# A change to a kernel

A Trainium2 kernel in Tile. Each change is traced through the code before it is run; then its result is given, and at the end why.

## The inputs

From the reference program:

~~~python
D_MODEL = 1024
BATCH = 1
SEQ = 256
DEPTH = 2
N_A_LAYERS = DEPTH // 2
N_B_LAYERS = DEPTH - N_A_LAYERS
N_META = 16
EPS = 1e-6
NEG_INF = -1e30
D_FF = 2816
GLA_HEADS = 4
GLA_DK = D_MODEL // 2 // GLA_HEADS
GLA_DV = D_MODEL // GLA_HEADS
GLA_QK = GLA_HEADS * GLA_DK
GLA_V = GLA_HEADS * GLA_DV
GLA_RANK = 16
GLA_TAU = 16.0
GLA_IN = 2 * GLA_QK + 2 * GLA_V + GLA_RANK
CHUNK = 64
N_Q_HEADS = 16
N_KV_HEADS = 4
HEAD_DIM = 64
GROUP = N_Q_HEADS // N_KV_HEADS
WINDOW = 128
ROT_DIM = HEAD_DIM // 4
ROPE_THETA = 500000.0
DEPTH_2 = 1
HG_HEADS = 4
HG_DK = 128
HG_DV = 128
HG_KEY_WIDTH = HG_HEADS * HG_DK
HG_WIDTH = HG_HEADS * HG_DV
HG_CHUNK = 64
MB_HEADS = 8
MB_DH = 64
MB_WIDTH = MB_HEADS * MB_DH
MB_BLOCK = 256
MB_TOPK = 3
MB_QCHUNK = 16
REL_BUCKETS = 32
REL_MAX_DIST = 128
N_GROUPS = 4
EXPERTS_PER_GROUP = 8
N_EXPERTS = N_GROUPS * EXPERTS_PER_GROUP
TOP_K = 2
EXPERT_HIDDEN = 512
MOE_BLOCK = 128
DN_ALPHA = (2.0 * DEPTH_2) ** 0.25
DN_BETA = (8.0 * DEPTH_2) ** -0.25
def setup_inputs(seed=0):
    out = dict(first_inputs(seed))
    for name, value in second_inputs(seed + 1).items():
        if name != "x":
            out[name + "_2"] = value
    return out
def setup_inputs(seed=0):
    import zlib
    import numpy as np
    out = dict(_drawn_inputs(seed))
    spreads = {}
    factors = {'gla_norm': 2.706,
     'kv_norm': 3.182,
     'swa_sinks': 8.0,
     'b_in_2': 8.0,
     'lb_logits_2': 7.995,
     'hg_norm_g_2': 3.565,
     'rel_bias_2': 3.22,
     'b_group_2': 38.335,
     'b_expert_2': 24.197,
     'ln2_b_2': 2.809}
    for name, (base, spread) in spreads.items():
        noise = np.random.default_rng([zlib.crc32(name.encode()), seed]).standard_normal(out[name].shape)
        drawn = base * np.exp(spread * noise) if base else spread * noise
        out[name] = __import__('jax').numpy.asarray(drawn.astype(out[name].dtype))
    for name, factor in factors.items():
        out[name] = (out[name] * factor).astype(out[name].dtype)
    return out
~~~

## The kernel

This version passes the check below. Parts that the changes do not touch are left out, as marked.

~~~python
import itertools
import math
from contextlib import ExitStack, contextmanager
import numpy as np
import concourse.bass as bass
import concourse.tile as tile
from concourse import mybir
F32 = mybir.dt.float32
F32R = mybir.dt.float32r
AF = mybir.ActivationFunctionType
ALU = mybir.AluOpType
AX = mybir.AxisListType.X
PSUM = bass.MemoryType.PSUM
P = 128
D = 1024
KT = D // P
NM = 16
S = 256
L = NM + S
DFF = 2816
NF = DFF // P
EPS = 1e-6
CH = 2048
HALF = 1024
NEG = -1e30
NE = 32
CAP = 64
ALPHA = 2.0 ** 0.25
CUTS = ((0, NM), (NM, P), (NM + P, P))
NATIVE = ((("gu", 1),), (("gu", 1),))
# ... lines 31 to 55 stand in the diff
    def __init__(self, raw, n):
        self.raw, self.n, self.parts = raw, n, {}
    def __call__(self, c, n):
        hi, lo = self.parts[c // HALF]
        c %= HALF
        return hi[:, c : c + n], lo[:, c : c + n]
class ExpertWeights:
    def __init__(self, net):
        self.net = net
        self.pieces = []
        for e in range(NE + 1):
            if e < NE:
# ... lines 68 to 88 stand in the diff
                kind, e, k = self.pieces[2 * n]
# ... lines 90 to 96 stand in the diff
            return k in FIRST
        return (kind, k) in NATIVE[e % 2]
    def splits(self, most=99, later=None):
        net = self.net
        while most and self.nsplit < len(self.pieces):
            i = self.nsplit
            if self.live >= (len(net.pairs) if i < len(self.pieces) - END else ROOM):
                return
            self.nsplit += 1
            if self.native(i):
                continue
            ring = net.pairs[net.half % len(net.pairs)]
            net.half += 1
            hi = ring.tile([P, HALF], F32R, tag="whi", name="whi")
            lo = ring.tile([P, HALF], F32R, tag="wlo", name="wlo")
            w = self.chunks[i // 2]
            src = w.raw[:, i % 2 * D : i % 2 * D + D]
            w.parts[i % 2] = (hi, lo)
            self.live += 1
            most -= 1
            if later is None:
                net.split(hi, lo, src)
                self.used(i)
            else:
                net.nc.scalar.copy(hi, src)
                later.append((i, lo, src, hi.bitcast(F32)))
    def low(self, i, lo, src, hi):
        self.net.TT(lo, src, hi, op=ALU.subtract)
        self.used(i)
    def used(self, i):
        self.left[i // 2] -= 1
        self.loads()
    def product(self, i, pss, xs, first, last, js=(0, 1)):
        mmul = self.net.mmul
        chunk = self.chunks[i // 2]
        if self.native(i):
            for j in js:
                c = i % 2 * D + j * 512
                wj = chunk.raw[:, c : c + 512]
                mmul(pss[j], xs.bitcast(F32), wj, start=first, stop=last)
            if 1 in js:
                self.used(i)
            return
        hi, lo = chunk.parts[i % 2]
        for part in (0, 1):
            for j in js:
                sl = slice(j * 512, j * 512 + 512)
                w = (hi, lo)[part][:, sl]
                mmul(pss[j], xs, w, start=first and not part, stop=last and part == 1)
        self.live -= 1 in js
class Feed:
    def __init__(self, net, ps, acc, T, gain, nxt, nT, ahead, split):
        self.net, self.T, self.nT, self.nxt, self.gain = net, T, nT, nxt, gain
# ... lines 150 to 153 left out
        net.mmul(pn, net.ones, acc, start=True, stop=False)
        net.mmul(pn, net.ones, last, start=False, stop=True)
# ... lines 156 to 168 left out
    def update(self, k):
        net, T = self.net, self.T
        if k:
            t = net.t(T)
            net.TT(t, net.y[:, k, :T], self.r, op=ALU.mult)
            self.add(k, t)
    def add(self, k, t):
        net, T = self.net, self.T
# ... lines 177 to 179 left out
        src = net.h[:, k, L - self.nT :]
# ... lines 181 to 183 left out
        net.act(hi, src, AF.Copy, scale=net.gains[:, self.nxt, k : k + 1])
        self.sq.append(net.square(src, self.nT))
    def low(self, k):
        net = self.net
        hi, lo = net.xh[:, k, : self.nT].bitcast(F32), net.xl[:, k, : self.nT]
        src = net.h[:, k, L - self.nT :]
# ... lines 190 to 193 left out
        net.stt(lo, src, g, hi, op0=ALU.mult, op1=ALU.subtract)
    def lead(self, get, ntile, x, T):
        net, ws = self.net, self.ahead
        pss = [net.mm()[:, :T] for _ in range(4)]
        pn = None if self.nxt is None else net.ax("ps_sum")[:, :T]
        def product(k, part):
            for i, j in ((0, 0), (1, 0)) if part == 0 else ((0, 1),):
                for m in range(4):
                    w = ws[m // 2]((k * 2 + m % 2) * P, P)[i]
# ... lines 203 to 209 left out
        for k in range(KT):
            self.update(k)
# ... lines 212 to 231 left out
        net.order.close()
        return pss
class Lead:
    def __init__(self, net, W, x, T):
        self.net, self.W, self.x, self.T, self.q = net, W, x, T, 0
    def step(self, q):
        net, T = self.net, self.T
        if not q:
            self.pss = [net.mm()[:, :T] for _ in range(4)]
            self.ws = [net.weights(self.W[c]) for c in range(2)]
        xq = (self.x[0][:, q, :T], self.x[1][:, q, :T])
        for m in range(4):
            w = self.ws[m // 2]((q * 2 + m % 2) * P, P)
            net.mm3(self.pss[m], w, xq, q == 0, q == KT - 1)
        self.q = q + 1
class Net:
    def __init__(self, nc, tc, A, ctx):
# ... lines 249 to 254 left out
        self.ordered = ctx.enter_context(ExitStack())
        pool = lambda name, bufs: ctx.enter_context(tc.tile_pool(name=name, bufs=bufs))
        self.const = pool("const", 1)
        self.raw = pool("raw", RAW)
        self.whl = pool("whl", WHL)
        self.yp = pool("yp", 1)
        self.xs = pool("xs", 1)
        self.xh = self.xs.tile([P, KT, L], F32R, tag="xh", name="xh")
        self.xl = self.xs.tile([P, KT, L], F32R, tag="xl", name="xl")
        self.pairs, self.half = [self.whl], 0
    @contextmanager
    def dense_pools(self):
        with ExitStack() as st:
            pool = lambda **k: st.enter_context(self.tc.tile_pool(**k))
            self.xp = pool(name="xp", bufs=1)
            self.h = self.xp.tile([P, KT, L], F32, name="h")
            self.tmp = pool(name="tmp", bufs=2)
            self.pmm = pool(name="pmm", bufs=5, space=PSUM)
            self.pax = pool(name="pax", bufs=3, space=PSUM)
            yield
    def consts(self, pool, names, temp=None):
        for k in names:
            ap = self.A[k]
            shape = list(ap.shape)
            if k.startswith("mask_b"):
                n = shape[1] * shape[2]
                raw = (temp or self.raw).tile([P, n if temp else CH], F32, tag="raw", name="raw_mask")[:, :n]
                self.nc.gpsimd.dma_start(raw, ap)
                t = pool.tile(shape, mybir.dt.uint8, name="c_" + k)
                self.V.tensor_copy(t, raw.rearrange("p (l t) -> p l t", t=P))
            else:
                t = pool.tile(shape, F32, name="c_" + k)
                self.nc.gpsimd.dma_start(t, ap)
            self.c[k] = t
    def mm(self, name="mm"):
        return self.pmm.tile([P, 512], F32, tag="mm", name=name)
    def ax(self, name="ax"):
        return self.pax.tile([P, 512], F32, tag="ax", name=name)
    def t(self, n, bufs=7):
        return self.tmp.tile([P, L], F32, tag="t", name="t", bufs=bufs)[:, :n]
    def work(self, n, tag):
        bufs = 1 if tag == "rstd" else 2
        return self.tmp.tile([P, L], F32, tag=tag, name=tag, bufs=bufs)[:, :n]
    def keep_warm(self, n, after=None, bank=None):
        x = self.ones if after is None else after[:, :P]
        ps = (bank or self.ax)("warm")[:, :P]
        for _ in range(n):
            self.mmul(ps, self.ones, x, start=True, stop=True)
    def ln_exp(self, after):
        with self.tc.issue_after(after.ins):
            self.nc.scalar.preload_act_table_set("natural_log_exp_and_others")
# ... lines 306 to 313 stand in the diff
    def split_hi(self, w, i):
        src = w.raw[:, i * HALF : i * HALF + HALF]
        hi = self.whl.tile([P, HALF], F32R, tag="whi", name="whi")
        lo = self.whl.tile([P, HALF], F32R, tag="wlo", name="wlo")
        self.nc.scalar.copy(hi, src)
        w.parts[i] = (hi, lo)
        return lambda: self.TT(lo, src, hi.bitcast(F32), op=ALU.subtract)
    def split_weights(self, w):
        with ExitStack() as st:
            if self.guard:
                self.guard[0] -= 1
                for ins in self.guard[1:]:
                    st.enter_context(self.tc.issue_after(ins.ins))
                if not self.guard[0]:
                    self.guard = None
            for i in range(2):
                if i not in w.parts:
                    self.split_hi(w, i)()
        return w
    def weights(self, ap):
        return self.split_weights(self.load(ap))
    def mm3(self, ps, w, x, start, stop):
        self.mmul(ps, w[0], x[0], start=start, stop=False)
        self.mmul(ps, w[0], x[1], start=False, stop=False)
        self.mmul(ps, w[1], x[0], start=False, stop=stop)
    def rstd(self, parts, T, n, eps_tile, tag="rstd"):
        ps = self.ax("ps_sum")[:, :T]
        for i, p in enumerate(parts):
            self.mmul(ps, self.ones, p, start=i == 0, stop=i == len(parts) - 1)
        return self.rstd_of(ps, T, n, eps_tile, tag)
    def rstd_of(self, ps, T, n, eps_tile, tag, then=None, use=None, guard=0):
        s, r0, w, a = (self.t(T) for _ in range(4))
        self.act(s, ps, AF.Ln, bias=eps_tile, scale=1.0 / n)
        first = self.act(r0, s, AF.Exp, scale=-0.5)
        self.V.tensor_scalar(
            w, ps, -0.5 / n, self.mhalf_eps[id(eps_tile)], op0=ALU.mult, op1=ALU.add
        )
        if then:
            then()
        self.TT(a, r0, r0, op=ALU.mult)
        if use:
            use(r0, None)
        self.TT(a, a, w, op=ALU.mult)
        if use:
            use(r0, a)
        r = self.work(T, tag)
        last = self.stt(r, a, 1.5, r0, op0=ALU.add, op1=ALU.mult)
        if guard:
            self.guard = [guard, first, last]
# ... lines 363 to 367 left out
    def add_sq(self, acc, src, T, first):
        if first:
            self.act(acc, src, AF.Square)
        else:
            sq = self.square(src, T)
            self.TT(acc, acc, sq, op=ALU.add)
# ... lines 374 to 376 left out
    def tiles(self, get, nk, ntile, x, T, evac, lead=False, first=None, then=None, early=False):
        ps = {}
        if self.feed:
            feed, self.feed = self.feed, None
            given = dict(enumerate(feed.ahead))
            ps = dict(enumerate(feed.lead(get, ntile, x, T)))
            if first:
                first()
# ... lines 385 to 392 left out
        def step(w, i, m, k):
# ... lines 394 to 397 left out
            if k == nk - 1:
                if first and m == 0:
                    first()
                evac(m, ps[m])
        c = fed
        if lead:
            ws = [get(0), get(1)]
            for k in range(nk):
                for m in range(4):
                    step(ws[m // 2], m % 2, m, k)
# ... lines 408 to 410 left out
        for c in range(c, ntile // 2):
            w = w or given.get(c) or get(c)
            now, w = w, None
            if c + 1 < ntile // 2 and early:
                w = get(c + 1)
# ... lines 416 to 423 left out
    def linear_tok(self, W, x, evac):
        pss = [self.mm("pt0"), self.mm("pt1")]
        for c in range(2):
            w = self.weights(W[c])
# ... lines 428 to 439 left out
        src = self.h[:, k, L - T :]
# ... lines 441 to 445 left out
        self.act(hi, src, AF.Copy, scale=g)
        self.stt(lo, src, g, hi.bitcast(F32), op0=ALU.mult, op1=ALU.subtract)
    def sum_sq(self, T):
        acc = self.work(T, "acc")
        for k in range(KT):
            self.add_sq(acc, self.h[:, k, L - T :], T, k == 0)
        return acc
# ... lines 453 to 460 left out
    def out_proj(self, W, nk, x, T, j, half, nxt, nT, ahead, lead=None, chunks=None):
        acc = self.work(T, "acc")
        def evac(m, ps):
            self.add_sq(acc, ps, T, m == 0)
# ... lines 465 to 467 left out
        chunks = chunks or {}
        def weight(m, q):
            c, i = divmod(m * nk + q, 16) if nk > KT else (m // 2, q * 2 + m % 2)
            if c not in chunks:
                chunks[c] = self.weights(W[c])
            return chunks[c](i * P, P)
        def step(ps, m, q):
            xq = (x[0][:, q, :T], x[1][:, q, :T])
            self.mm3(ps, weight(m, q), xq, q == 0, q == nk - 1)
        first = 4 if lead else 0
        if lead:
            while lead.q < nk:
# ... lines 480 to 482 left out
        for m in range(first, KT - 1):
# ... lines 484 to 488 left out
        ahead = [self.load(w) for w in ahead]
# ... lines 490 to 493 left out
        self.order = ExitStack()
        self.order.enter_context(order)
        ps = self.mm()[:, :T]
        cuts = (0, 6, 14, 22) if nk > KT else (0, 2, 4, 8)
        split = lambda: [self.split_hi(ahead[c], i) for c, i in itertools.islice(todo, 1)]
# ... lines 499 to 504 left out
        self.feed = Feed(self, ps, acc, T, gain, nxt, nT, ahead, split)
    def ffn(self, T, layer, which, nxt, nT, ahead, r=None, between=None):
# ... lines 507 to 510 left out
        R = [r]
        def first():
            R[0] = self.rstd_h(T) if r is None else r
        with self.tc.tile_pool(name="ffn", bufs=1) as fp:
# ... lines 515 to 531 left out
            def get(c):
                if idx == 0 and c < 2:
                    return self.split_weights(self.early[c])
                return self.weights(A["w_ffn_in"][idx, c])
            W, chunks = A["w_ffn_out"][idx], {}
            def then():
                chunks[0] = self.weights(W[0])
            args = dict(lead=True, first=first, then=then, early=EARLY)
            self.linear(get, KT, 2 * NF, x, T, evac, **args)
# ... lines 541 to 543 left out
            self.out_proj(W, NF, f, T, j0 + 1, True, nxt, nT, ahead, chunks=chunks)
# ... lines 545 to 554 left out
    def gla(self):
# ... lines 556 to 558 left out
        R = []
        with self.tc.tile_pool(name="gla", bufs=1) as gp:
            sr = gp.tile([P, 8, T], F32, name="sr")
            for hd in range(4):
# ... lines 563 to 572 left out
                get = lambda c: self.weights(A["gla_w_in"][2 * hd + c])
                first = (lambda: R.append(self.rstd_h(T))) if hd == 0 else None
                self.linear(get, KT, 4, x, T, evac, lead=hd == 0, first=first)
# ... lines 576 to 582 left out
            get = lambda c: self.weights(A["gla_w_in"][8 + c])
            self.linear(get, KT, 8, x, T, evac_r)
# ... lines 585 to 591 left out
    def gla_decay(self, gp, x, r):
        T = L
        wlr = self.raw.tile([P, CH], F32, tag="raw", name="wlr")[:, : KT * NM]
# ... lines 595 to 607 left out
        for n, (t0, tn) in enumerate(CUTS):
# ... lines 609 to 616 left out
            gk.append(g)
        return gk
    def gla_head(self, gp, hd, q, k, vM, vA, gk, ot):
# ... lines 620 to 636 left out
        for n, (src, c) in enumerate(((bA, 1), (bB, 2), (bB, 3))):
            ex(qd[:, L + n * P : L + n * P + P], src, c, 1.0)
        ex(kd[:, :NM], b[:, :NM], 0, -1.0)
        for n, (src, c) in enumerate(((bA, 1), (bA, 2), (bB, 3))):
# ... lines 641 to 644 left out
        mult = dict(op0=ALU.mult, op1=ALU.mult)
# ... lines 646 to 653 left out
        pm = self.ax("pm")[:NM, :T]
# ... lines 655 to 660 left out
        at, am = w(3 * P, "gat"), w(T, "gam")[:NM]
        self.nc.gpsimd.memset(at, 0.0)
# ... lines 663 to 665 left out
        V.copy_predicated(
            three(at), self.c["mask_b1"].broadcast_to([P, 2, P]), three(pa[:, : 3 * P])
        )
        V.copy_predicated(am[:, :NM], msk[:NM, :NM], pm[:, :NM])
        self.nc.scalar.copy(at[:, P : 2 * P], pa[:, P : 2 * P])
        self.nc.scalar.copy(am[:, NM:], pm[:, NM:])
        sqs, pos = [], []
        for j in range(2):
# ... lines 674 to 676 left out
            mmul(po[:, NM:], vA[:, 0, vs], at[:, : 2 * P], start=False, stop=False)
            mmul(po[:, NM + P :], vA[:, 1, vs], at[:, 2 * P :], start=False, stop=True)
            sqs.append(self.square(po, T))
            pos.append(po)
# ... lines 681 to 684 left out
    def turned(self, r, T, cos, sin):
        out = []
        for tag, table in (("cosr", cos), ("sinr", sin)):
            out.append(self.blk.tile([P, L], F32, tag=tag, name=tag)[:, :T])
            self.TT(out[-1], table, r, op=ALU.mult)
        return out
    def rope(self, dsts, src, T, tables):
        ps = self.ax("ps_rope")[:, :T]
        ab = [self.t(T) for _ in range(2)]
        for x, table in zip(ab, tables):
# ... lines 695 to 700 left out
    def shared_kv(self):
# ... lines 702 to 706 left out
        R = []
# ... lines 708 to 715 left out
        get = lambda c: self.weights(self.A["w_kv"][c])
        tables = []
        def first():
            R.append(self.rstd_h(T))
            tables.extend(self.turned(R[0], T, self.c["cos"], self.c["sin"]))
        self.linear(get, KT, 4, (self.xh, self.xl), T, evac, lead=True, first=first)
        return R[0]
    def swa(self):
        nc, A, T = self.nc, self.A, S
        x = (self.xh, self.xl)
        with self.tc.tile_pool(name="swa", bufs=1) as sp:
# ... lines 727 to 736 left out
            get = lambda c: self.weights(A["swa_w_q"][c])
            tables = []
            def first():
                r = self.rstd_h(T)
                tables.extend(self.turned(r, T, self.c["cos_q"], self.c["sin_q"]))
            tiles = self.tiles(get, KT, 8, x, T, evac, lead=True, first=first)
# ... lines 743 to 745 left out
            for p2 in range(2):
                for u, (n, jj) in enumerate(units):
                    pend.append((p2, n, jj, self.swa_scores(sp, q, p2, n, jj)))
# ... lines 749 to 757 left out
    def swa_scores(self, sp, q, p2, n, jj):
# ... lines 759 to 762 left out
        neg, den, es, mx = (st[:, i] for i in range(4))
        for j in range(2):
# ... lines 765 to 774 left out
            for z in range(2):
                hd = (2 * p2 + z) * 4 + jj * 2 + j
                c = 2 * z + j
                self.V.tensor_tensor_reduce(
# ... lines 779 to 785 left out
                    accum_out=mx[:, c : c + 1],
                )
        self.V.tensor_scalar(neg, mx, -1.0, None, op0=ALU.mult)
# ... lines 789 to 791 left out
        self.TT(two(es), sinks, two(mx), op=ALU.subtract)
# ... lines 793 to 836 left out
    def first_block(self):
        with self.tc.tile_pool(name="blk1", bufs=1) as self.blk:
# ... lines 839 to 867 left out
    def router(self):
        w, (g, b) = self.c["w_router"], (self.c["ln1_f"][:, i] for i in range(2))
        raw = self.raw.tile([P, CH], F32, tag="raw", name="bw")
        bw = raw[:, : KT * 36].rearrange("p (k e) -> p k e", k=KT)
        part = raw[:, KT * 36 : KT * 36 + 36]
# ... lines 873 to 878 left out
    def rel_bias_tiles(self, temp):
# ... lines 880 to 891 left out
        wr = self.attc.tile([P, CH], F32, name="wr")
        src = bass.AP(scr.tensor, scr.offset, [[1, P], [384, 8], [1, 256]])
# ... lines 894 to 918 left out
    def mixers(self, right):
# ... lines 920 to 926 left out
        mix, mix2 = (self.tc.tile_pool(name=name, bufs=1) for name in ("mix", "mix2"))
        with mix as mp, ExitStack() as early:
            logs = early.enter_context(mix2)
# ... lines 930 to 939 left out
            def silu(dst, src, b):
                s = self.t(T)
                marks.append(act(s, src, AF.Sigmoid, bias=b))
# ... lines 943 to 961 left out
            def lin(m0, m1, lead=False):
                get = lambda c: self.weights(A["w_in_2"][m0 // 2 + c])
                ev = lambda m, ps: evac(m0 + m, ps)
                self.linear(get, KT, m1 - m0, x, T, ev, lead)
# ... lines 966 to 985 left out
            ap = right.enter_context(self.tc.tile_pool(name="att", bufs=1, side="right"))
            at = ap.tile([P, 4, 3, P], F32, name="hat")
            nc.gpsimd.memset(at, 0.0)
            self.hgrn_scores(ap, at, 0, q, k, lfh, lfl)
            tok(vi, 0)
            self.hgrn_scores(ap, at, 1, q, k, lfh, lfl)
# ... lines 992 to 1001 left out
            self.hgrn_out(at, vi, sg, ho, oah, oal)
            right.close()
            raw2 = self.tc.tile_pool(name="raw2", bufs=RAW2, side="right")
            self.raw2 = self.ctx.enter_context(raw2)
            ch, cl = t_([KT, T], "ch", F32R, "qk"), t_([KT, T], "cl", F32R, "vv")
            for c in range(4):
                wg = self.weights(A["w_in_2"][14 + c])
                w = self.weights(A["w_proj"][c])
# ... lines 1010 to 1030 left out
            early.close()
            whl2 = self.tc.tile_pool(name="whl2", bufs=1, side="right", reuse_waits="tile")
            self.pairs = [self.whl] + [self.ctx.enter_context(whl2)] + [self.whl] * (WHL - 1)
# ... lines 1034 to 1045 left out
            for c in range(2):
                w = self.weights(A["w_out_2"][c])
# ... lines 1048 to 1054 left out
            ws = [self.weights(A["w_out_2"][c]) for c in (2, 3)]
            for n, j in ((0, 0), (0, 1), (1, 0), (1, 1)):
                for kk in range(4, KT):
                    product(ws[kk // 2 - 2], n, kk, (j,))
            self.expert_weights = ExpertWeights(self)
            self.expert_weights.splits(2)
            ET = mybir.EngineType
            engines = {ET.PE, ET.Activation, ET.DVE}
            self.ordered.enter_context(self.tc.manual_schedule(engines=engines))
            rt = self.tc.tile_pool(name="rt", bufs=1, side="right")
            self.rt_stack = self.ctx.enter_context(ExitStack())
            self.rt = self.rt_stack.enter_context(rt)
            return self.layer_norm_logits(z, ln1, t_([D], "xn", tag="vv"))
    def hgrn_scores(self, mp, at, hp, q, k, lfh, lfl):
# ... lines 1069 to 1072 left out
        for lv in range(9):
# ... lines 1074 to 1095 left out
            if lv == 0:
# ... lines 1097 to 1102 left out
                self.nc.scalar.copy(at[:, hs, 1], pv)
# ... lines 1104 to 1119 left out
            for i in range(2):
                V.copy_predicated(at[:, 2 * hp + i, 0:3:2], mask, pv[:, i])
    def hgrn_out(self, at, vi, sg, o, oh, ol):
        T = S
        for hd in range(4):
            hs = slice(hd * P, hd * P + P)
            po = self.ax("pho")[:, :T]
            a = at[:, hd]
# ... lines 1128 to 1195 left out
    def layer_norm_logits(self, z, ln1, xn1):
        V, TT, stt, act, nc, C = self.V, self.TT, self.stt, self.act, self.nc, self.c
        xt = self.yp.tile([P, 2, D], F32, tag="y", name="xt")
        xth = self.xs.tile([P, 2, D], F32R, tag="xh", name="xth")
# ... lines 1200 to 1208 left out
        def hi(n, cs):
            nc.scalar.copy(xth[:, n, cs], xt[:, n, cs])
        def lo(n, cs):
            TT(xtl[:, n, cs], xt[:, n, cs], xth[:, n, cs].bitcast(F32), op=ALU.subtract)
# ... lines 1213 to 1262 left out
        xtl = self.xs.tile([P, 2, D], F32R, tag="xl", name="xtl")
# ... lines 1264 to 1275 left out
        self.expert_weights.splits(WHI, self.later)
# ... lines 1277 to 1279 left out
        for name, es in (("el", slice(4, 36)), ("gl", slice(0, 4))):
            k = es.stop - es.start
            lg.append(rt.tile([P, 2, k], F32, name=name))
            TT(lg[-1], pv[:, :, es], br[:, :, es].broadcast_to([P, 2, k]), op=ALU.add)
        rest = ((1, 0), (0, 1), (1, 1))
        return xth, xtl, lg, [lambda n=n, j=j: lo(n, halves[j]) for n, j in rest]
    def route(self, lg, rest):
# ... lines 1287 to 1290 left out
        t_ = lambda shape, name: rt.tile([P] + shape, F32, name=name)
# ... lines 1292 to 1301 left out
        *_, (m1, o1), (gm, goh) = itertools.chain(
            *zip(first_max(el, 8, 8, "r1"), first_max(gl, 2, 4, "rg"))
# ... lines 1304 to 1310 left out
        small = lambda name, shape, dt=F32: self.const.tile([P] + shape, dt, name=name)
        rank, wgt = small("rank", [2, 32]), small("wgt", [2, 32])
        both = t_([2, 32], "both")
        grouped = lambda ap: ap.rearrange("p n (g e) -> p (n g) e", g=4)
        TT(grouped(both), o1, o2, op=ALU.add)
        TT(grouped(both), grouped(both), goh.broadcast_to([P, 8, 8]), op=ALU.mult)
        counts = [self.pgu.tile([P, 512], F32, tag="gu", name="rank") for _ in range(2)]
        counts = [ps[:, :32] for ps in (*counts, self.pm("counts"))]
        for i, ps in enumerate(counts):
            for n in range(min(i, 1) + 1):
                w = C["before"] if n == i else self.ones
                self.mmul(ps, w, both[:, n], start=n == 0, stop=n == min(i, 1))
        self.keep_warm(WARM5, bank=self.pm)
        rest.pop(0)()
        for n in range(2):
            stt(rank[:, n], counts[n], 1.0, both[:, n], op0=ALU.add, op1=ALU.mult)
        ex = t_([8, 1], "ex")
        act(ge, ge, AF.Exp)
        ci, cm = small("ci", [1], mybir.dt.int32), t_([1], "cm")
        rest.insert(1, lambda: V.reduce_max(cm, counts[2], axis=AX))
        def weights():
            pg = t_([2, 1], "pg")
            V.tensor_copy(ci, cm)
            TT(ex, m2, m1, op=ALU.subtract)
            act(ex, ex, AF.Exp)
            V.reduce_sum(pg, ge, axis=AX)
            e4, w1, w2 = ex.rearrange("p (n g) o -> p n (g o)", n=2), t_([2, 4], "w1"), t_([2, 4], "w2")
            stt(w1, e4, 1.0, pg.broadcast_to([P, 2, 4]), op0=ALU.add, op1=ALU.mult)
            V.reciprocal(w1, w1)
            TT(w1, w1, goh.rearrange("p (n g) o -> p n (g o)", n=2), op=ALU.mult)
            TT(w2, e4, w1, op=ALU.mult)
            for oh, w in ((o1, w1), (o2, w2)):
                wb = w.rearrange("p n (g o) -> p (n g) o", o=1).broadcast_to([P, 8, 8])
                TT(oh, oh, wb, op=ALU.mult)
            TT(grouped(wgt), o1, o2, op=ALU.add)
            return wgt
        return rank, ci, weights
    def pm(self, name):
        return self.pm_pool.tile([P, 512], F32, tag="pm", name=name)
    def moe(self, xth, xtl, lg, rest, out):
        nc, tc = self.nc, self.tc
        with ExitStack() as st:
            pool = lambda **k: st.enter_context(tc.tile_pool(reuse_waits="tile", **k))
            pacc = pool(name="pacc", bufs=1, space=PSUM)
            self.pgu = pool(name="pgu", bufs=2, space=PSUM)
            self.pm_pool = pool(name="pm", bufs=2, space=PSUM)
            acc = [
                [pacc.tile([P, 512], F32, name=f"acc{n}{j}") for j in range(2)]
                for n in range(2)
# ... lines 1360 to 1372 stand in the diff
                self.overflow(xth, xtl, rank, wgt, acc)
            self.layer_norm_out(acc, out)
    def residual(self, xth, xtl, acc, n, j):
        cs = slice(j * 512, j * 512 + 512)
# ... lines 1377 to 1388 stand in the diff
        def one_hot(q, parts):
            es = slice(4 * q, 4 * q + 4)
            if 0 in parts:
                G[q] = tile_([P, 2, 4, 2, CAP], "G", 2, F32R)
            io = C["iota"].rearrange("p (o c) -> p o c", o=1).broadcast_to([P, 4, CAP])
            for z, n in (divmod(i, 2) for i in parts):
                col = rank[:, n, es].rearrange("p (e o) -> p e o", o=1)
                col = col.broadcast_to([P, 4, CAP])
                TT(G[q][:, n, :, z], io, col, op=ALU.is_equal)
        def gather(q, k):
            ps = self.pm("pg")
            for z, src in enumerate((xth, xtl)):
                for n in range(2):
                    pz = ps[:, z * 256 : z * 256 + 256]
                    xk = src[:, n, k * P : k * P + P]
                    mmul(pz, xk, G[q][:, n, :, 0], start=n == 0, stop=n == 1)
            return ps
        def gathered(q, k, ps, copy):
            xq[q, k] = tile_([P, 4, 2, CAP], "xq", XQ, F32R)
            copy(xq[q, k], ps.rearrange("p (z e c) -> p e z c", z=2, e=4))
        def gate_up(i, e, k, pss):
            xs = xq[e // 4, k][:, e % 4].rearrange("p z c -> p (z c)")
            product(i, pss, xs, k == 0, k == KT - 1)
        def copy_sums(pss):
            gs = tile_([P, 2, 512], "gs")
            for j in range(2):
                nc.scalar.copy(gs[:, j], pss[j])
            return gs
        def turn(ps, gs, j):
            for k in range(4):
                po = ps[:, (4 * j + k) * CAP : (4 * j + k + 1) * CAP]
                mmul(po, gs[:, j, k * P : k * P + P], self.fold, start=True, stop=True)
        def hidden(ps):
            sl = tile_([P, 4 * CAP], "sl")
            act(sl, ps[:, : 4 * CAP], AF.Silu)
            TT(sl, sl, ps[:, 4 * CAP :], op=ALU.mult)
            return sl
        def hidden_split(hid):
            hT = tile_([P, 4, 2, CAP], "hT", 1, F32R)
            hv = hid.rearrange("p (k c) -> p k c", k=4)
            self.split(hT[:, :, 0], hT[:, :, 1], hv)
            return hT
        def slots(ps, e):
            ge = [
                G[e // 4][:, n, e % 4].rearrange("p z c -> p (z c)").bitcast(F32)
                for n in range(2)
            ]
            for n in range(2):
                nc.tensor.transpose(ps[:, n * P : n * P + P], ge[n], C["ident"])
            pw = ps[:, 2 * P : 2 * P + 1]
            for n in range(2):
                mmul(pw, ge[n], wgt[:, n, e : e + 1], start=n == 0, stop=n == 1)
            return ps
        def slots_copy(ps):
            sT = tile_([P, 2 * P], "sT", 2, F32R)
            nc.scalar.copy(sT, ps[:, : 2 * P])
            ws = tile_([P, 1], "ws", 2)
            V.tensor_copy(ws, ps[:, 2 * P : 2 * P + 1])
            return sT, ws
        def down(i, k, py, hT, js=(0, 1)):
            product(i, py, hT[:, k].rearrange("p z c -> p (z c)"), k == 0, k == 3, js)
        def weigh(y, py, ws, j):
            act(y[:, 0, j], py[j], AF.Copy, scale=ws)
            yh = y[:, 0, j].bitcast(F32)
            stt(y[:, 1, j], py[j], ws, yh, op0=ALU.mult, op1=ALU.subtract)
        def weighted(py, ws):
            y = self.yp.tile([P, 2, 2, 512], F32R, tag="y", name="ye")
            for j in range(2):
                weigh(y, py, ws, j)
            return y
        def scatter(e, sT, y, n, j):
            st = sT[:, n * P : n * P + P]
            last = e == NE - 1
            mmul(acc[n][j], st, y[:, 0, j], start=False, stop=False)
            mmul(acc[n][j], st, y[:, 1, j], start=False, stop=last)
# ... lines 1464 to 1469 stand in the diff
        def ahead(k):
            if k >= 2:
                copy = V.tensor_copy if k % 2 else nc.scalar.copy
                gathered(0, k - 2, first.pop(k - 2), copy)
            if k < KT:
                first[k] = gather(0, k)
        for k in range(4):
            ahead(k)
        splits()
        pend = {}
        gs = prev = new = None
        i = 0
        for e in range(-1, NE - 1):
            nxt = e + 1
            q, x = divmod(nxt, 4)
            pss = [self.pgu.tile([P, 512], F32, tag="gu", name="gu") for _ in range(2)]
            for k in range(KT):
                gate_up(i, nxt, k, pss)
                i += 1
                if e < 0 and k + 4 < KT + 2:
                    ahead(k + 4)
                for gq, gk, ps in pend.pop("gather", ()):
                    gathered(gq, gk, ps, nc.scalar.copy)
                if (x, k) in ONE_HOT and q + 1 < NE // 4:
                    one_hot(q + 1, ONE_HOT[x, k])
                if e == 0 and k == 0:
                    wgt = weights()
                    self.rt_stack.close()
                if e == 0 and k == 1:
                    one_hot(0, (2, 3))
                if e == 0 and 0 < k < 4:
                    self.residual(xth, xtl, acc, *divmod(k, 2))
                if e >= 0:
                    if k == TURN:
                        ph = self.pm("pht")
                        turn(ph, gs, 0)
                    if k == TURN + 1:
                        turn(ph, gs, 1)
                    if k == SLOTS:
                        pT = slots(self.pm("psT"), e)
                    if k == TURN + 2:
                        hid = hidden(ph)
                    if k == HSPLIT:
                        hT = hidden_split(hid)
                    if k == SLOTS + 1:
                        new = slots_copy(pT)
                if e > 0 and k in SCATTER:
                    scatter(e - 1, *prev, *SCATTER[k])
                if q + 1 < NE // 4:
                    for gk in GATHER.get((x, k), ()):
                        pend.setdefault("gather", []).append((q + 1, gk, gather(q + 1, gk)))
                if k < KT - 1:
# ... lines 1522 to 1527 stand in the diff
                py = [self.pm("py") for _ in range(2)]
                for k in range(4):
                    down(i, k, py, hT)
                    i += 1
                    if e > 0 and KT + k in SCATTER:
                        scatter(e - 1, *prev, *SCATTER[KT + k])
                    if k < (3 if e < NE - 2 else 1):
                        splits()
                if e < NE - 2:
                    prev = (new[0], weighted(py, new[1]))
                    splits()
        e = NE - 1
        ph, pT = (self.pgu.tile([P, 512], F32, tag="gu", name="last") for _ in range(2))
        for j in range(2):
            turn(ph, gs, j)
        slots(pT, e)
        later = []
        splits(len(ew.pieces) - ew.nsplit - 2)
        splits(1, later)
        ew.low(*later.pop())
        y = weighted(py, new[1])
        hid = hidden(ph)
        splits(1, later)
        hT = hidden_split(hid)
        last = slots_copy(pT)
        for piece in later:
            ew.low(*piece)
        for j in range(2):
            for n in range(2):
                scatter(e - 1, new[0], y, n, j)
        py = [self.pm("py") for _ in range(2)]
        y = self.yp.tile([P, 2, 2, 512], F32R, tag="y", name="ye")
        for j in range(2):
            for k in range(4):
                down(i + k, k, py, hT, (j,))
            weigh(y, py, last[1], j)
        for j in range(2):
            for n in range(2):
# ... lines 1566 to 1572 stand in the diff
        with self.tc.tile_pool(name="ln", bufs=1) as ln, order:
            new = lambda n, name: ln.tile([P, n], F32, name=name)
            sums, squares, shift, r1 = new(2, "sums"), new(2, "squares"), new(1, "shift"), new(1, "r1")
            junk = new(512, "junk")
            for j in range(2):
                act(junk, acc[1][j], AF.Identity, accum_out=sums[:, j : j + 1])
            self.nc.scalar.preload_act_table_set("sqrt_and_others")
            v = [new(D, f"v{n}") for n in range(2)]
            cols = [slice(j * 512, j * 512 + 512) for j in range(2)]
            g, b = ln2[:, 0], ln2[:, 1]
            bs, mv, r0 = new(12, "bs"), new(2, "mv"), new(1, "r0")
            bs = bs.rearrange("p (j s) -> p j s", j=2)
            for j in range(2):
                V.bn_stats(bs[:, j], acc[0][j])
            V.bn_aggr(mv, bs)
            mean = mv[:, 0:1]
            act(r0, mv[:, 1:2], AF.Sqrt, bias=self.eps5)
            def centre(n, j, c, op):
                cs = cols[j]
                stt(v[n][:, cs], acc[n][j], c, g[:, cs], op0=op, op1=ALU.mult)
            def scale(n, j, r):
                cs = cols[j]
                stt(v[n][:, cs], v[n][:, cs], r, b[:, cs], op0=ALU.mult, op1=ALU.add)
                self.nc.sync.dma_start(out[n * P : n * P + P, cs], v[n][:, cs])
            a, z = sums[:, 0:1], sums[:, 1:2]
            V.tensor_scalar(shift, a, z, -1.0 / D, op0=ALU.add, op1=ALU.mult)
            for j in range(2):
                act(junk, acc[1][j], AF.Square, bias=shift, accum_out=squares[:, j : j + 1])
            for j in range(2):
                centre(0, j, mean, ALU.subtract)
            V.reciprocal(r0, r0)
            for j in range(2):
                scale(0, j, r0)
            a, z = squares[:, 0:1], squares[:, 1:2]
            V.tensor_scalar(r1, a, z, 1.0 / D, op0=ALU.add, op1=ALU.mult)
            act(r1, r1, AF.Sqrt, bias=self.eps5)
            for j in range(2):
                centre(1, j, shift, ALU.add)
            V.reciprocal(r1, r1)
            for j in range(2):
                scale(1, j, r1)
    def overflow(self, xth, xtl, rank, wgt, acc):
        nc, A, C = self.nc, self.A, self.c
        V, TT = nc.vector, nc.vector.tensor_tensor
        mmul = nc.tensor.matmul
        with ExitStack() as st:
            pool = lambda **k: st.enter_context(self.tc.tile_pool(**k))
            ov = pool(name="ov", bufs=1)
            dr = pool(name="ovd", bufs=1, space=bass.MemoryType.DRAM)
            over = ov.tile([P, 2, NE], F32, name="over")
            V.tensor_scalar(over, rank, CAP + 0.5, None, op0=ALU.is_ge)
            TT(over, over, wgt, op=ALU.mult)
# ... lines 1625 to 1632 left out
            for k in range(KT):
                ps = self.pm("ox")[:, :S]
                for n in range(2):
                    for z, src in enumerate((xth, xtl)):
# ... lines 1637 to 1642 left out
            with self.tc.For_i(0, NE, 1) as e:
# ... lines 1644 to 1649 left out
                for c in range(4):
                    w = self.raw.tile([P, CH], F32, tag="raw", name="ow")
# ... lines 1652 to 1667 left out
                for c in range(2):
                    w = self.raw.tile([P, CH], F32, tag="raw", name="ow")
# ... lines 1670 to 1681 left out
            for n in range(2):
                for j in range(2):
# ... lines 1684 to 1689 left out
                    TT(acc[n][j], acc[n][j], t, op=ALU.add)
    def setup(self):
        nc = self.nc
        new = lambda shape, name: self.const.tile(shape, F32, name=name)
# ... lines 1694 to 1696 left out
        self.early = [self.load(w_in[0, c], start=False) for c in range(2)]
        def start(k, n, half=None):
            nc.sync.dma_start(self.h[:, k : k + n], self.A["h0"][:, k : k + n])
            for c in range(0 if half is None else 2):
                sl = slice(half * HALF, half * HALF + HALF)
                nc.sync.dma_start(self.early[c].raw[:, sl], w_in[0, c, :, sl])
# ... lines 1703 to 1714 left out
        self.mhalf_eps = {id(self.eps6): -0.5 * EPS, id(self.eps5): -0.5e-5}
        self.y = self.yp.tile([P, KT, L], F32, tag="y", name="y")
# ... lines 1717 to 1725 left out
def kmajor(w, cols):
    K, M = w.shape
# ... lines 1728 to 1730 left out
def layouts(i):
# ... lines 1732 to 1741 left out
    o["w_ffn_out"] = np.ascontiguousarray(w).reshape(4, NF // 2, P, CH)
# ... lines 1743 to 1764 left out
    o["w_tok_2"] = np.stack(
        [
            np.ascontiguousarray(
                w[:, c : c + 512].reshape(2, 4, P, 512).transpose(0, 2, 1, 3)
            ).reshape(2, P, CH)
# ... lines 1770 to 1779 left out
    o["w_out_2"] = np.ascontiguousarray(w).reshape(4, P, CH)
# ... lines 1781 to 1788 left out
    for name, src, n in (("w_gu", "w_gate_up_2", 4), ("w_dn", "w_down_2", 2)):
        w = a[src][0].reshape(NE, n, 2, P, D).transpose(0, 1, 3, 2, 4)
        o[name] = np.ascontiguousarray(w).reshape(NE, n, P, CH)
    ln = np.concatenate([a["ln2_g_2"], a["ln2_b_2"]])
    o["ln2"] = np.ascontiguousarray(np.broadcast_to(ln.reshape(-1), (P, 2 * D)))
# ... lines 1794 to 1827 left out
    for e in range(7):
# ... lines 1829 to 1831 left out
        levels.append(m)
        masks.append((si // (2 * b) == ti // (2 * b)) & (si < r) & (ti >= r))
    masks.append(si == ti)
# ... lines 1835 to 1841 left out
def build(nc, A, out):
    with tile.TileContext(nc) as tc, ExitStack() as ctx:
        net = Net(nc, tc, A, ctx)
        with net.dense_pools():
            net.setup()
            net.first_block()
            dram = tc.tile_pool(name="dram", bufs=1, space=bass.MemoryType.DRAM)
            right = ExitStack()
            with tc.tile_pool(name="blk2", bufs=1) as net.blk, dram as net.dram:
                attc = tc.tile_pool(name="attc", bufs=1, side="right")
                net.attc = right.enter_context(attc)
# ... lines 1853 to 1856 left out
def kernel(**inputs):
# ... lines 1858 to 1861 left out
    for name, a in layouts(inputs).items():
        arrays["in_" + name] = a
        A[name] = nc.dram_tensor(
            "in_" + name, a.shape, mybir.dt.from_np(a.dtype), kind="ExternalInput"
# ... lines 1866 to 1870 left out
~~~

## The check

Each version is built for the chip and then run in the instruction-level simulator with its race detector on. The run must end, and the outputs must be finite and agree with the reference within bounds. A version can fail by a data race, a semaphore race, a deadlock, NaN or inf, wrong values, a read of memory that it has not written, or a refusal by the build. The simulator fills memory that was never written with NaN and refuses most reads of bytes that still belong to an earlier tile. Tile gives a tile its slot at its first write; tiles of one tag take their slots in the order in which the code first writes them, while other ready work may be reordered; a deadlock over slots is found when the kernel is built. The race detector takes semaphore waits and drains, with what follows from them, as order. Queue order serves between TensorE's matmuls and transposes, except in the row-tile case below; on another engine it does not order a compute instruction's write after an earlier compute instruction's read, whatever the distance. It also counts as data races, when nothing orders them, two engines on one PSUM bank and 32-partition quadrant, reads included; two matmuls from different row tiles of one tiling mode into one bank and quadrant; and two Pool instructions in which different Q7 cores both read or both write the same 16 partitions, the cores being counted from each operand's start partition. A wait on an engine's compute instruction covers its earlier compute instructions. Most reads of SBUF or PSUM bytes last written under another tensor's name are refused, padding included.

## Change 1, to the kernel above

~~~diff
--- before.py
+++ after.py
@@ -31,25 +31,26 @@
 TURN = 2
 SLOTS = 4
 HSPLIT = 5
-FIRST = (1, 4)
+FIRST = (5,)
 WHI = 1
 WARM = 10
 WARM2 = 3
 WARM3 = 2
 WARM4 = 15
 WARM5 = 3
+ONCE = 3
+IN_Y = 7
 END = 14
 ROOM = 5
 EARLY = False
 RAW = 4
 WHL = 5
 RAW2 = 6
-RAW3 = 1
 SCATTER = {2: (0, 0), 4: (0, 1), 8: (1, 0), 9: (1, 1)}
-XQ = 11
+XQ = 10
 ONE_HOT = {(0, 5): (0,), (0, 6): (1,), (1, 0): (2,), (1, 6): (3,)}
 GATHER = {
-    (1, 2): (0,), (1, 5): (1,), (2, 5): (2,),
+    (1, 2): (0,), (1, 5): (1,), (3, 2): (2,),
     (3, 3): (3,), (3, 4): (4,), (3, 5): (5,), (3, 6): (6,), (3, 7): (7,),
 }
 class Weights:
@@ -68,21 +69,24 @@
                 self.pieces += [("gu", e, k) for k in range(KT)]
             if e:
                 self.pieces += [("dn", e - 1, k) for k in range(4)]
-        rings = [net.raw2] * RAW2 + [net.raw] * RAW
-        self.bufs = {id(net.raw2): RAW2, id(net.raw): RAW, None: RAW3}
-        self.rings, self.lap = rings, rings[:1] + [None] * RAW3 + rings[1:]
-        self.raw3, self.held = None, {k: [] for k in self.bufs}
-        self.chunks, self.left = [], [2] * (len(self.pieces) // 2)
+        self.chunks, self.left = {}, [2] * (len(self.pieces) // 2)
+        self.pools = {"raw2": (net.raw2, RAW2), "raw": (net.raw, RAW)}
+        self.held = {k: [] for k in ("raw2", "raw", "raw3", "once", "y")}
+        first = ["raw2"] * RAW2 + ["raw"] * RAW
+        ids = [n for n in range(len(self.left) + 1) if n not in (ONCE, IN_Y)]
+        at = len(first) + 2
+        ids[at:at] = [ONCE, IN_Y]
+        lap = first[1:] + ["raw2", "raw3"]
+        self.plan = list(zip(ids, itertools.chain(first, lap[-2:], ["once", "y"], itertools.cycle(lap))))
         self.nsplit = self.live = 0
         self.loads()
     def loads(self):
-        while len(self.chunks) <= len(self.left):
-            n, first = len(self.chunks), len(self.rings)
-            ring = self.rings[n] if n < first else self.lap[(n - first) % len(self.lap)]
-            key = ring and id(ring)
-            held, bufs = self.held[key], self.bufs[key]
-            ring = ring or self.raw3
-            if not ring or len(held) >= bufs and self.left[held[-bufs]]:
+        while len(self.chunks) < len(self.plan):
+            n, ring = self.plan[len(self.chunks)]
+            if ring not in self.pools:
+                return
+            (pool, bufs), held = self.pools[ring], self.held[ring]
+            if len(held) >= bufs and self.left[held[-bufs]]:
                 return
             held.append(n)
             if n < len(self.left):
@@ -90,7 +94,7 @@
                 src = self.net.A["w_gu" if kind == "gu" else "w_dn"][e, k // 2]
             else:
                 src = self.net.A["ln2"]
-            self.chunks.append(self.net.load(src, ring=ring))
+            self.chunks[n] = self.net.load(src, ring=pool, tag="y" if ring == "y" else "raw")
     def native(self, i):
         kind, e, k = self.pieces[i]
         if (kind, e) == ("gu", 0):
@@ -306,8 +310,8 @@
     def split(self, hi, lo, src):
         self.nc.scalar.copy(hi, src)
         self.TT(lo, src, hi.bitcast(F32), op=ALU.subtract)
-    def load(self, ap, n=CH, start=True, ring=None):
-        raw = (ring or self.raw).tile([P, CH], F32, tag="raw", name="raw")
+    def load(self, ap, n=CH, start=True, ring=None, tag="raw"):
+        raw = (ring or self.raw).tile([P, CH], F32, tag=tag, name="raw")
         if start:
             self.nc.sync.dma_start(raw[:, :n], ap)
         return Weights(raw, n)
@@ -1360,13 +1364,17 @@
             ]
             with ExitStack() as inner:
                 pool = lambda **k: inner.enter_context(tc.tile_pool(reuse_waits="tile", **k))
-                ml = pool(name="ml", bufs=1)
-                self.expert_weights.raw3 = pool(name="raw3", bufs=RAW3)
+                self.mg, raw3, self.mx = (pool(name=k, bufs=1) for k in ("mg", "raw3", "mx"))
+                self.once = ExitStack()
+                once = tc.tile_pool(name="once", bufs=1, reuse_waits="tile")
+                once = self.once.enter_context(once)
+                self.later_pool = lambda: pool(name="mh", bufs=1)
+                self.expert_weights.pools.update(raw3=(raw3, 1), once=(once, 1))
                 self.expert_weights.loads()
                 self.residual(xth, xtl, acc, 0, 0)
                 self.keep_warm(WARM4, bank=self.pm)
                 rank, ci, weights = self.route(lg, rest)
-                wgt = self.experts(ml, xth, xtl, rank, weights, rest, acc)
+                wgt = self.experts(xth, xtl, rank, weights, rest, acc)
                 self.ordered.close()
             rv = nc.values_load(ci[0:1, 0:1])
             with tc.If(rv > CAP):
@@ -1377,12 +1385,13 @@
         parts = ((self.sch, xth), (self.sch, xtl), (self.scl, xth))
         for i, (s, x) in enumerate(parts):
             self.mmul(acc[n][j], s, x[:, n, cs], start=i == 0, stop=False)
-    def experts(self, ml, xth, xtl, rank, weights, rest, acc):
+    def experts(self, xth, xtl, rank, weights, rest, acc):
         nc, A, C = self.nc, self.A, self.c
         V, TT, stt, mmul, act = self.V, self.TT, self.stt, self.mmul, self.act
-        tile_ = lambda shape, tag, bufs=1, dt=F32: ml.tile(
-            shape, dt, tag=tag, name=tag, bufs=bufs
-        )
+        pools = dict(G=self.mg, sT=self.mg, ws=self.mg, xq=self.mx)
+        def tile_(shape, tag, bufs=1, dt=F32):
+            pool = pools.get(tag) or pools["rest"]
+            return pool.tile(shape, dt, tag=tag, name=tag, bufs=bufs)
         ew = self.expert_weights
         product, splits = ew.product, ew.splits
         G, xq = {}, {}
@@ -1464,6 +1473,8 @@
         one_hot(0, (0, 1))
         for part in rest:
             part()
+        ew.pools["y"] = (self.yp, 1)
+        ew.loads()
         for piece in self.later:
             ew.low(*piece)
         first = {}
@@ -1522,6 +1533,9 @@
                     splits()
             for gq, gk, ps in pend.pop("gather", ()):
                 gathered(gq, gk, ps, nc.scalar.copy)
+            if e < 0:
+                self.once.close()
+                pools["rest"] = self.later_pool()
             gs = copy_sums(pss)
             splits()
             if e >= 0:
@@ -1566,7 +1580,7 @@
                 scatter(e, last[0], y, n, j)
         return wgt
     def layer_norm_out(self, acc, out):
-        ln2 = self.expert_weights.chunks[-1].raw.rearrange("p (i d) -> p i d", i=2)
+        ln2 = self.expert_weights.chunks[len(self.expert_weights.left)].raw.rearrange("p (i d) -> p i d", i=2)
         V, act, stt = self.V, self.act, self.stt
         ET = mybir.EngineType
         order = self.tc.manual_schedule(engines={ET.Activation, ET.DVE})
~~~

### Trace

1. The diff, in order.
- Constants: `FIRST` becomes `(5,)`, `ONCE = 3` and `IN_Y = 7` are new, `RAW3` goes, `XQ` drops from 11 to 10, and gather 2 moves from (2, 5) to (3, 2).
- `ExpertWeights`: chunks become a dict, with a `plan` of (chunk, ring) pairs over raw2, raw, raw3, once and y.
- `load` takes a tag.
- `moe`: pools `ml` and `raw3` become `mg`, `raw3`, `mx`, a short-lived `once`, and a later `mh`.
- `tile_`: G, sT, ws go to `mg`, xq to `mx`, the rest to `mh`.
- `ew.pools["y"]` is enabled after `rest`; `once` closes after expert 0's gate/up; `layer_norm_out` looks ln2 up by key.

2. The plan. There are 32*8 + 32*4 = 384 pieces, so 192 chunks, plus id 192 for ln2. `first` has 10 entries and `at` is 12. The ids run 0,1,2,4,5,6 (raw2), 8,9,10,11 (raw), 12 (raw2), 13 (raw3), 3 (once), 7 (y), 14 and on. `lap` is five raw2, four raw, raw2, raw3: 11 entries. Both lists cover 193 positions. ln2 is position 192, cycle index 178, and 178 mod 11 = 2, which is raw2. Would ln2 sit in a pool closed by `inner`? No, `raw2` was entered on `self.ctx`.

3. Is each chunk in the dict before `self.chunks[i // 2]`? The constructor loads ten chunks and stops at 12, since `left[0]` is 2. `splits(2)` now takes pieces 0 and 1, as piece 1 is no longer native, so chunk 0 is spent and 12 loads. `splits(WHI, self.later)` takes piece 2 of chunk 1. In `moe` the pools update and `loads()` bring 13 and 3, then stop at "y". After `rest`, y is added and `loads()` brings 7. Only then does the open `splits()` run: live is 3, pieces 3 and 4 are split, 5 is native, 6 (chunk 3) makes live 6, the length of `pairs`. Chunk 3 is present. Piece 7 follows gate_up 0. Chunk 7 (pieces 14, 15) comes later still.

4. Can the plan stall in the middle? Chunk 14 needs `held[-6]` of raw2 [0,1,2,4,5,6,12], which is 1, spent when piece 3 is split. Then 15 waits on 2, 16 on 4, 17 on 5, 18 on 6; 19 to 22 on 8 to 11; 23 on 12; 24 on 13; 25 on 14. After that each waits on one 11 earlier. Splits lead by about six live pieces, some three or four chunks with natives, so 11 is ample. The last id waits on 181, spent well before the end. No lookup misses.

5. The y slot. `yp` has one slot for tag "y", sized by `[P, KT, L]`: 8704 bytes; chunk 7 takes 8192. The prior owner is `xt`. Does a deferred `lo` still read xt after chunk 7 is created? `for part in rest: part()` precedes the enabling line, and residual reads xth and xtl. The next owner is `ye` in `weighted` at e = 0. Pieces 14 and 15 must be split before it: they are expert 1's k = 6 and 7, multiplied in the e = 0 loop before `down`, and only k = 1 is native there. So code order is xt, chunk 7, ye, each released by earlier work. For the slot, the DMA waits only on DVE and ACT work traced before it.

6. The once slot. Pieces 6 and 7 are copied and subtracted before gate_up 6 and 7, and `once.close()` stands after that loop. Does a later load use once? The cycle never names it. `mh` is then entered above `mx`, where once stood. Stack order holds: once closes before mh opens, and `inner` later closes mh, mx, raw3, mg. `rt` and its later close are on the right side.

7. Space. Expert tiles: G 2*4096, sT 2*1024, small ws, xq 10*2048 = 20480. mh holds gs 4096, sl 1024, hT 2048, together 7168, under once's 8192. The old ml held 11 xq tiles plus that same 7168. The change is -2048 + 8192 - 7168 = -1024 bytes. Growth is negative.

8. Is `pools["rest"]` read before being set? gs is first, directly after the assignment; sl and hT occur only for e >= 0. G and xq map directly. gs is fully written by two copies, so no old chunk-3 bytes are read, and slot reuse waits for that chunk's splits.

9. xq with ten slots. Eight tiles serve group q; q+1's tiles 0 and 1 take the two spare. Tile 2 needs xq[q,0], last read by gate_up(4q+3, 0). It is gathered at (3, 2) and copied at (3, 3), after that read in PE order. Tile 3 is copied at (3, 4) against xq[q,1]; tile 7 is copied after the loop against xq[q,5]. All readers precede. With the old (2, 5) position ten slots would have blocked, and the move closes that.

10. PSUM pool `pm`, two slots, at x = 3. At k = 2, `ph` takes one and gather 2 the other. At k = 3, `gathered` copies gather 2 out on ACT, `turn(ph, gs, 1)` runs, and gather 3 needs a slot. ph is held until `hidden` at k = 4, and ACT reaches gather 3's copy before `hidden`. If slots rotated strictly, gather 3 would wait on ph and ACT would close a cycle. Slots are however taken from a free pool, so gather 3 takes gather 2's freed slot. At k = 4 its copy comes before `slots`, which reuses that one; `hidden` then frees ph before gather 4. At k = 5 gather 4's copy and `slots_copy` precede the next gathers' copies. No cycle.

11. Gather operands. Gather uses `G[q][:, n, :, 0]`, parts 0 and 1, written at (0, 5) and (0, 6), ahead of (1, 2). Native piece 5 multiplies `xs.bitcast(F32)` by the raw F32 tile, the same form as other native pieces. PSUM start and stop flags still fall on k = 0 and 7, and only the mix of native and split pieces moves. As the Trainium skill's PSUM page says, the first matmul of a group must clear the bits; k = 0 does, with its hi part.

12. Weighing. Chunk order, y, once, space and xq close on printed lines. The riskiest new access is gather 3 taking a `pm` slot while `ph` is held; it closes through the copy of gather 2 at `gathered(gq, gk, ps, nc.scalar.copy)` freeing a slot. The remaining risk is a slot deadlock there. The forecast is a pass.

Verdict before the run: it passes the check (chance of passing: 80 in 100).

### Result

The version passed the check.

## Why change 1 passed

A near version deadlocked:

~~~text
DeadlockException: Deadlock detected!
Tile xq_15425 (needed by I-15426, InstTensorCopy from kernel.py::1417) is waiting for a slot of tag 'xq' (without tag= or offset=, a tile's tag is its name) of pool 'mx' (bufs=10); all of that tag's slots are held by xq_15022, xq_15029, xq_15056, xq_15071, xq_15086, xq_15101, xq_15116, xq_15126, xq_15218, xq_15275.
Tile py_15443 (needed by I-15445, InstMatmult from kernel.py::149) is waiting for a slot of tag 'pm' of pool 'pm' (bufs=2); all of that tag's slots are held by pg_15410, py_15442.
[cut]
~~~

From that version to this one:

~~~diff
--- before.py
+++ after.py
@@ -51,5 +51,5 @@
 ONE_HOT = {(0, 5): (0,), (0, 6): (1,), (1, 0): (2,), (1, 6): (3,)}
 GATHER = {
-    (1, 2): (0,), (1, 5): (1,), (2, 5): (2,),
+    (1, 2): (0,), (1, 5): (1,), (3, 2): (2,),
     (3, 3): (3,), (3, 4): (4,), (3, 5): (5,), (3, 6): (6,), (3, 7): (7,),
 }
~~~

The tightest place is the `xq` tag after `XQ` falls from 11 to 10. Group q holds eight tiles, and gathers 0 and 1 of group q+1 take the two spares. The copy of gather 2 then needs a slot that `xq[q, 0]` frees, and its last reader is `gate_up` of the group's fourth expert at k = 0.

With `(3, 2): (2,)` the gather is traced after that `gate_up`, and its copy at k = 3. The reader is ahead of the copy, so the slot comes free. Tiles 3 to 7 likewise reuse tiles 1 to 5 after their last reads.

The near version gathered 2 at `(2, 5)` and copied it at k = 6, before the fourth expert began. Its message shows ten `xq` tiles holding every slot while I-15426, likely that copy, waits. The uncopied `pg_15410` and `py_15442` fill both `pm` slots, so the matmul I-15445 waits for `py_15443`. The `gate_up` that would free `xq[q, 0]` stands behind it in TensorE order, which closes the cycle.

The rule, from the code and the message: a tile's slot must come free by work that does not stand behind that tile's first write. The build of the near version stopped there, so nothing reached a chip.

The trace in hindsight. The forecast was right. Step 9 decided it: it placed the last read of `xq[q, 0]`, ran tile 2 through tile 7, and said that ten slots at the old (2, 5) position would have blocked, which the near version's message confirms. Step 12 ranked the `pm` slots as the riskiest access; the recorded near failure begins at `xq`, with `pm` as its second link. Step 5's "waits only on DVE and ACT work" rests on left-out lines. The pass settles the slot doubt of step 10 for the build; strict rotation of `pm` was not run.

To carry over. When a tag loses a slot in a software-pipelined loop, find for each prefetched tile the last reader of the slot it will reuse, and check that this reader is traced before the prefetch's first write. Check too whether the waiting copy holds a PSUM slot that the reader's engine needs first.
